# A change to a kernel

A Trainium2 kernel in raw Bass. Each change is traced through the code before it is run; then its result is given, and at the end why.

## The inputs

From the reference program:

~~~python
D_MODEL = 1024
BATCH = 1
SEQ = 256
DEPTH = 2
N_EVEN = (DEPTH + 1) // 2
N_ODD = DEPTH // 2
DN_ALPHA = (2.0 * DEPTH) ** 0.25
DN_BETA = (8.0 * DEPTH) ** -0.25
LN_EPS = 1e-5
NEG = -1e30
Q_BLOCK = 128
GM_WIDTH = D_MODEL // 2
GM_GROUPS = 4
GM_GROUP_DIM = GM_WIDTH // GM_GROUPS
GM_CHUNK = 128
MLA_HEADS = 8
MLA_NOPE = 64
MLA_ROPE = 32
MLA_V = 64
MLA_Q_RANK = D_MODEL // 4
MLA_KV_RANK = D_MODEL // 8
ROPE_BASE = 10000.0
AB_IN = 2 * GM_WIDTH + MLA_Q_RANK + MLA_KV_RANK + MLA_ROPE
AB_MIX = GM_WIDTH + MLA_HEADS * MLA_V
AB_SPLITS = (GM_WIDTH, 2 * GM_WIDTH, 2 * GM_WIDTH + MLA_Q_RANK,
             2 * GM_WIDTH + MLA_Q_RANK + MLA_KV_RANK)
NSA_HEADS = 16
NSA_GROUPS = 2
NSA_HPG = NSA_HEADS // NSA_GROUPS
NSA_DH = 64
NSA_CMP_LEN = 32
NSA_CMP_STRIDE = 16
NSA_CMP_HIDDEN = 256
NSA_SEL_LEN = 64
NSA_TOPK = 8
NSA_SEL_QBLOCK = 64
NSA_WINDOW = 512
NSA_BRANCHES = 3
NSA_KV = NSA_GROUPS * NSA_DH
C_MIX = NSA_HEADS * NSA_DH
NSA_FORCE = 1e4
MOE_GROUPS = 4
TOP_K = 2
def setup_inputs(seed=0):
    out = dict(first_inputs(seed))
    for name, value in second_inputs(seed + 1).items():
        if name != "x":
            out[name + "_2"] = value
    return out
def setup_inputs(seed=0):
    import zlib
    import numpy as np
    out = dict(_drawn_inputs(seed))
    spreads = {}
    factors = {'ab_gm_ln_b': 3.218,
     'ab_mla_q_norm': 4.335,
     'c_gate_b': 2.726,
     'mlstm_b_i_2': 45.608,
     'mlstm_norm_w_2': 3.019,
     'norm_xattn_w_2': 8.0,
     'norm_mem_w_2': 3.113,
     'norm_final_w_2': 8.411}
    for name, (base, spread) in spreads.items():
        noise = np.random.default_rng([zlib.crc32(name.encode()), seed]).standard_normal(out[name].shape)
        drawn = base * np.exp(spread * noise) if base else spread * noise
        out[name] = __import__('jax').numpy.asarray(drawn.astype(out[name].dtype))
    for name, factor in factors.items():
        out[name] = (out[name] * factor).astype(out[name].dtype)
    return out
~~~

## The kernel

This version passes the check below. Parts that the changes do not touch are left out, as marked.

~~~python
import math
from contextlib import ExitStack
import numpy as np
import concourse.bass as bass
from concourse import mybir
F32 = mybir.dt.float32
F32R = mybir.dt.float32r
I32 = mybir.dt.int32
U32 = mybir.dt.uint32
ALU = mybir.AluOpType
ACT = mybir.ActivationFunctionType
AX_X = mybir.AxisListType.X
P = 128
TOK = 256
TT = TOK // P
D = 1024
KD = D // P
# ... lines 18 to 24 left out
RMS_EPS = 1e-6
class Signal:
    def __init__(self, sem):
        self.sem, self.count, self.base = sem, 0, 0
    def up(self, n=1):
        self.count += n
        return self.sem, n
    def at(self, n):
        assert n > 0
        return self.sem, self.base + n
    def now(self):
        return self.sem, self.count
class WeightRing:
# ... lines 38 to 54 left out
    def next(self, src, split=False):
# ... lines 56 to 63 left out
    def take(self, pe, src):
        tile = self.next(src)
        pe.wait_ge(*tile.landed)
        return tile.whole
class Tile:
# ... lines 69 to 74 left out
    def round_high(self, act):
# ... lines 76 to 78 left out
        self.ring.nc.scalar.activation(self.high, self.whole, ACT.Copy).then_inc(self.ring.high_ready, 1)
    def leave_low(self, dve):
        dve.wait_ge(self.ring.high_ready, self.s + 1)
        self.ring.nc.vector.tensor_tensor(self.low, self.whole, self.high.bitcast(F32), ALU.subtract).then_inc(self.ring.split_ready, 1)
# ... lines 83 to 91 left out
    return nc.tensor.matmul(out, ll, rh, start=False, stop=stop)
def k_tiles(w):
    return w.rearrange("(k p) n -> p k n", p=P)
class Core:
    def __init__(self, nc, ctx):
# ... lines 97 to 103 stand in the diff
        times = self.names[name] = self.names.get(name, 0) + 1
        return (ctx or self.ctx).enter_context(
            self.nc.sbuf_tensor(name if times == 1 else f"{name}_{times}", shape, dt))
    def sb_twice(self, name, shape, ctx=None):
# ... lines 108 to 112 left out
    def new_sem(self, name):
        return self.ctx.enter_context(self.nc.semaphore(name))
    def sig(self, name):
        if name not in self.signals:
            self.signals[name] = Signal(self.new_sem(name))
        return self.signals[name]
    def link(self, eng, ins):
# ... lines 120 to 122 left out
        eng.wait_ge(*s.now())
    def dve(self, ins):
        self.link(self.nc.vector, ins)
    def act(self, ins):
# ... lines 127 to 136 stand in the diff
            pe.wait_ge(s.sem, total)
        @self.block.scalar
        def _(act):
            act.drain().then_inc(*s.up())
            act.wait_ge(s.sem, total)
        @self.block.vector
# ... lines 143 to 152 stand in the diff
    nc = c.nc
    c.ident = c.sb("ident", [P, P])
    c.tri01 = c.sb("tri01", [P, P])
    c.ones = c.sb("ones", [P, P])
    c.S, c.S_rounded = c.sb_twice("scores", [P, 2, 8, TOK])
    c.PT, c.PT_rounded = c.sb_twice("probs_turned", [P, 2, 512])
    c.diag = c.PT[:, :, :].rearrange("p j (t n) -> p j t n", n=P)[:, :, 0:TT]
    c.scaled = c.S[:, :, :, :].rearrange("p a b t -> p (a b t)")[:, 0:TT * D].rearrange("p (t d) -> p t d", d=D)
    c.neg_max, c.row_sum = c.sb("neg_max", [P, 2, 8]), c.sb("row_sum", [P, 2, 8])
    c.recip = c.sb("recip", [P, 8])
    c.stats, c.rstd = c.sb("norm_stats", [P, 4, 8, 2]), c.sb("norm_rstd", [P, 4, 8, 1])
    c.var, c.newton = c.sb("norm_var", [P, 4, 8, 1]), c.sb("norm_newton", [P, 8, 1])
    c.bn = c.sb("norm_parts", [P, 8, 2, 6])
    c.gain, c.bias = c.sb("gain", [P, D]), c.sb("bias", [P, D])
    c.mask = c.sb("mask", [P, TOK])
    c.x = c.sb("x", [P, TT, D])
    c.xT, xl = c.sb_twice("xT", [P, KD, TOK])
    c.spare_x, c.xh = c.sb_twice("xT_high", [P, KD, TOK])
    c.xl = xl
    c.xs = (c.xh[:, :, :], xl[:, :, :])
    c.psum = c.ctx.enter_context(nc.psum_tensor("psum", [P, 8, 512], F32))
# ... lines 174 to 188 left out
    def _(act):
        act.dma_start(c.x[:, :, :], c.arg["x"][0].rearrange("(t p) d -> p t d", p=P)).then_inc(*x_landed.up(16))
        act.wait_ge(*x_landed.now())
# ... lines 192 to 195 left out
    def _(pool):
        for dst, src in items:
            pool.dma_start(dst, src, allow_slow_non_contiguous=True).then_inc(*landed.up(16))
def load_params(c, items):
    landed = c.sig("params_landed")
    @c.block.scalar
    def _(act):
        for dst, src in items:
            act.dma_start(dst, src, allow_slow_non_contiguous=True).then_inc(*landed.up(16))
        act.wait_ge(*landed.now())
def bcast(v, n=P):
    return v.partition_broadcast(n)
def transpose_stage(c, groups, join=True, before=None):
    nc = c.nc
    turned, copied = c.sig("blocks_turned"), {"act": c.sig("turned_copied_act"), "dve": c.sig("turned_copied_dve"),
                                              "both": c.sig("turned_split")}
    high = c.sig("turned_high")
    @c.block.tensor
    def _(pe):
        for g, (ins, dst, who) in enumerate(groups):
# ... lines 216 to 222 left out
            last.then_inc(*turned.up())
    def copies(eng, name, copy):
        for g, (ins, dst, who) in enumerate(groups):
# ... lines 226 to 233 left out
            eng.wait_ge(*turned.at(g + 1))
            copy(dst, src).then_inc(*copied[name].up())
    @c.block.scalar
    def _(act):
        copies(act, "act", lambda d, s: nc.scalar.activation(d, s, ACT.Copy))
    @c.block.vector
    def _(dve):
        copies(dve, "dve", nc.vector.tensor_copy)
    if join:
        c.join()
def split_copy(c, name, eng, dst, src, ready, high, done):
    hi, lo = dst
    if name == "act":
        eng.wait_ge(*ready)
        c.nc.scalar.activation(hi, src, ACT.Copy).then_inc(*high.up())
    else:
        done_now = done.up()
        eng.wait_ge(high.sem, high.base + done.count - done.base)
        c.nc.vector.tensor_tensor(lo, src, hi.bitcast(F32), ALU.subtract).then_inc(*done_now)
def rows_to_columns(c, src, dst, n, join=True):
# ... lines 254 to 263 left out
def norm_stage(c, items, join=True, done=None):
    nc = c.nc
    stats = c.stats
# ... lines 267 to 269 left out
        for j, it in enumerate(items):
# ... lines 271 to 281 left out
                    nc.vector.tensor_tensor_reduce(it["dst"][:, i, :], s, s, 1.0 / w, 0.0, ALU.mult,
                                                   ALU.add, m[:, i, 1:2])
            dve.drain()
            nc.vector.tensor_scalar(c.var[:, j, 0:n, :], m[:, 0:n, 1:2], it["eps"], None, ALU.add).then_inc(*have_stats.up())
    @c.block.scalar
    def _(act):
        for j, it in enumerate(items):
            n = it["src"].shape[1]
            act.wait_ge(*have_stats.at(j + 1))
            nc.scalar.activation(c.rstd[:, j, 0:n, :], c.var[:, j, 0:n, :], ACT.Sqrt).then_inc(*have_rstd.up())
    @c.block.vector
    def _(dve):
        for j, it in enumerate(items):
            if it["kind"] == "ln":
                for i in range(it["src"].shape[1]):
                    nc.vector.scalar_tensor_tensor(it["dst"][:, i, :], it["src"][:, i, :], stats[:, j, i, 0:1],
                                                   it["gain"], ALU.subtract, ALU.mult)
        for j, it in enumerate(items):
# ... lines 300 to 305 left out
                    last = nc.vector.scalar_tensor_tensor(dst, dst, r, it["bias"], ALU.mult, ALU.add)
# ... lines 307 to 309 left out
                    last = nc.vector.scalar_tensor_tensor(dst, src, r, it["gain"], ALU.mult, ALU.mult)
# ... lines 311 to 315 left out
def inverse_root(c, r, v, h):
    nc = c.nc
    nc.vector.drain()
    c.dve(nc.vector.reciprocal(r, r))
    c.dve(nc.vector.tensor_tensor(h, r, r, ALU.mult))
    c.dve(nc.vector.tensor_tensor(h, h, v, ALU.mult))
    c.dve(nc.vector.tensor_scalar(h, h, -0.5, 1.5, ALU.mult, ALU.add))
    c.dve(nc.vector.tensor_tensor(r, r, h, ALU.mult))
def rms_scales(c, j, src, gain, y, landed):
    nc = c.nc
    summed, rooted, ready = c.sig(f"squares_summed_{j}"), c.sig(f"rms_root_{j}"), c.sig(f"rms_diagonal_{j}")
    ss, var, r = c.stats[:, j, 0:TT, 0:1], c.var[:, j, 0:TT, :], c.rstd[:, j, 0:TT, :]
    @c.block.scalar
    def _(act):
        if landed is not None:
            act.wait_ge(*landed)
        for t in range(TT):
            junk = c.psum[:, 4 * j + 2 * t:4 * j + 2 * t + 2, :].rearrange("p a b -> p (a b)")
            nc.scalar.activation(junk, src[:, t, :], ACT.Square, accum_out=c.stats[:, j, t, 0:1])
        act.drain().then_inc(*summed.up())
    @c.block.vector
    def _(dve):
        if landed is not None:
            dve.wait_ge(*landed)
        for t in range(TT):
            nc.vector.tensor_tensor(y[:, t, :], src[:, t, :], gain, ALU.mult)
        dve.wait_ge(*summed.now())
        nc.vector.tensor_scalar(var, ss, 1.0 / D, RMS_EPS, ALU.mult, ALU.add).then_inc(*rooted.up())
    @c.block.scalar
    def _(act):
        act.wait_ge(*rooted.now())
        nc.scalar.activation(r, var, ACT.Sqrt).then_inc(*rooted.up())
    @c.block.vector
    def _(dve):
        dve.wait_ge(*rooted.now())
        inverse_root(c, r, var, c.newton[:, 0:TT, :])
        for t in range(TT):
            nc.vector.tensor_scalar(c.diag[:, j, t, :], c.ident[:, :], c.rstd[:, j, t, :], None, ALU.mult)
        dve.drain().then_inc(*ready.up())
def rms_columns(c, parts, join=True):
    nc = c.nc
    turned, high, done = c.sig("rms_turned"), c.sig("rms_high"), c.sig("rms_split")
# ... lines 358 to 360 left out
    def _(pe):
        for g, (j, y, dst, k0, t) in enumerate(groups):
            pe.wait_ge(*c.sig(f"rms_diagonal_{j}").now())
            for i in range(4):
                last = nc.tensor.matmul(c.psum[:, bank(g), i * P:(i + 1) * P], y[:, t, (k0 + i) * P:(k0 + i + 1) * P],
                                        c.diag[:, j, t, :], start=True, stop=True)
            last.then_inc(*turned.up())
    def copies(eng, which, copy):
        for g, (j, y, dst, k0, t) in enumerate(groups):
            at = lambda d: d[:, k0:k0 + 4, t * P:(t + 1) * P]
            result = c.psum[:, bank(g), :].rearrange("p (k t) -> p k t", k=4)
            if isinstance(dst, tuple):
                split_copy(c, ("act", "dve")[which], eng, tuple(at(d) for d in dst), result, turned.at(g + 1), high, done)
            elif g % 2 == which:
                eng.wait_ge(*turned.at(g + 1))
                copy(at(dst), result)
    @c.block.scalar
    def _(act):
        copies(act, 0, lambda d, s: nc.scalar.activation(d, s, ACT.Copy))
    @c.block.vector
    def _(dve):
        copies(dve, 1, nc.vector.tensor_copy)
# ... lines 383 to 386 left out
        self.xT, self.w, self.n0, self.width, self.who, self.take = xT, w, n0, width, who, take
# ... lines 388 to 392 left out
        src = k_tiles(self.w)[:, :, self.n0:self.n0 + self.width]
# ... lines 394 to 396 left out
        self.ready = (c.ring.used, self.tiles[-1].n + 1)
# ... lines 398 to 432 left out
class Own:
    def __init__(self, fill, who, take):
        self.fill, self.who, self.take, self.tiles = fill, who, take, []
    def claim(self, c):
        c.own_products += 1
        self.ready = (c.sig("own_products").sem, c.own_products)
# ... lines 439 to 444 left out
        self.who, self.run = who, run
def split(eng, name, tiles):
    for tile in tiles:
        if tile.s is not None and name not in tile.split_by:
# ... lines 449 to 457 left out
    def _(act):
        split(act, "act", tiles)
    @c.block.vector
    def _(dve):
        split(dve, "dve", tiles)
def projection(c, jobs, join=True, then=None):
    taken = {"act": c.sig("results_taken_act"), "dve": c.sig("results_taken_dve")}
    order, jobs = jobs, [x for x in jobs if not isinstance(x, Step)]
# ... lines 466 to 468 left out
    def _(pe):
        for j, job in enumerate(jobs):
            if j >= 4:
                w0 = jobs[j - 4].who
                pe.wait_ge(*taken[w0].at(sum(x.who == w0 for x in jobs[:j - 3])))
            job.multiply(c, pe, j % 4)
    def takes(eng, name):
        for job in order:
# ... lines 477 to 483 left out
            if job.who == name:
                eng.wait_ge(*job.ready)
                job.take(job.out(c, j % 4)).then_inc(*taken[name].up())
    @c.block.scalar
    def _(act):
        takes(act, "act")
    @c.block.vector
    def _(dve):
        takes(dve, "dve")
    if join:
# ... lines 494 to 504 stand in the diff
    probs, turned, copied = c.sig("probs_ready"), c.sig("probs_turned"), c.sig("turned_probs_copied")
    pv_group, written = c.sig("pv_group_done"), c.sig("outputs_written")
    kts = [t + 1 if causal else TT for t, _ in batches]
    quads = n // 4
    units = [(j, h) for j in range(len(batches)) for h in range(quads)]
    groups, of_unit = [], []
    for u, (j, h) in enumerate(units):
# ... lines 512 to 519 left out
    def _(pe):
        def scores(u):
            (j, h), nk = units[u], kts[units[u][0]] * P
            t, b = batches[j]
            if u >= 2:
                pe.wait_ge(*scaled.at(u - 1))
# ... lines 526 to 529 left out
        def turn(g):
# ... lines 531 to 537 left out
            last.then_inc(*turned.up())
# ... lines 539 to 563 left out
    def _(act):
        def exps(u, part):
            j, h = units[u]
            nk, parts = kts[j] * P, len(of_unit[u])
# ... lines 568 to 578 left out
        for u in range(len(units)):
            mine = of_unit[u]
            more = len(of_unit[u + 1]) if gated is None and u + 1 < len(units) else 0
            for x, g in enumerate(mine):
                act.wait_ge(*turned.at(g + 1))
                if g >= PTS:
                    act.wait_ge(*pv_group.at(g - PTS + 1))
                nc.scalar.activation(PT[g % PTS], c.psum[:, 4 + g % 2, :], ACT.Copy).then_inc(*copied.up())
# ... lines 587 to 591 left out
    def _(dve):
        def finish(u):
# ... lines 594 to 606 left out
            o = c.psum[:, 6 + u % 2, 0:4 * dv]
            dst = out(t, b)[:, 4 * h:4 * h + 4, :]
            if paired:
                rr = rr.rearrange("p (a b) -> p b a", a=2).unsqueeze(3).broadcast_to([P, 2, 2, dv])
                o = o.rearrange("p (b a d) -> p b a d", a=2, d=dv)
                dst = dst.rearrange("p (b a) d -> p b a d", a=2)
            else:
                rr = rr.unsqueeze(2).broadcast_to([P, 4, dv])
                o = o.rearrange("p (b d) -> p b d", d=dv)
# ... lines 616 to 622 stand in the diff
                dve.wait_ge(*turned.at(last_group[u - 4]))
            sc = c.psum[:, 2 * (u % 2):2 * (u % 2) + 2, :].rearrange("p a (b k) -> p (a b) k", b=2)[:, :, 0:nk]
            dst = S[:, u % 4, :, 0:nk]
            if gated is not None and nk == TOK:
                for i in range(4):
                    last = nc.vector.tensor_tensor_reduce(dst[:, i, :], sc[:, i, :], gated[0](t, nk)[:, i, :], scale, 0.0,
                                                          ALU.mult, ALU.add, row_sum[:, u % 4, i:i + 1])
                dve.drain().then_inc(*scaled.up())
                dve.wait_ge(*scaled.now())
                dve.drain().then_inc(*probs.up(len(of_unit[u])))
            elif gated is not None:
                nc.vector.scalar_tensor_tensor(dst, sc, scale, gated[0](t, nk), ALU.mult, ALU.mult).then_inc(*scaled.up())
                dve.wait_ge(*scaled.now())
                nc.vector.tensor_reduce(row_sum[:, u % 4, :], dst, AX_X, ALU.add).then_inc(*probs.up(len(of_unit[u])))
            elif signs[u] < 0:
                for i in range(4):
                    nc.vector.tensor_tensor_reduce(dst[:, i, :], sc[:, i, :], bias(t, h, nk)[:, i, :], -scale, 3e38,
                                                   ALU.add, ALU.min, neg_max[:, u % 4, i:i + 1])
                dve.drain().then_inc(*scaled.up())
                maxed.up()
                dve.drain().then_inc(maxed.sem, 1)
            else:
                if bias is None:
                    nc.vector.tensor_scalar(dst, sc, scale, None, ALU.mult).then_inc(*scaled.up())
                else:
# ... lines 648 to 659 stand in the diff
MLA_H, MLA_NOPE, MLA_ROPE, MLA_V = 8, 64, 32, 64
MLA_QK = MLA_NOPE + MLA_ROPE
MLA_QR, MLA_KVR = 256, 128
ROPE_BASE = 10000.0
def causal_bias(c):
    def bias(t, h, nk):
        m = c.mask[:, TOK - nk:TOK]
        return m.unsqueeze(1).broadcast_to([P, 4, nk])
# ... lines 668 to 673 left out
def post_norm(c, columns=True):
# ... lines 675 to 677 left out
    def _(dve):
        dve.wait_ge(*landed)
    norm_stage(c, [dict(src=c.x[:, :, :], dst=c.x[:, :, :], kind="ln", eps=LN_EPS, gain=c.gain[:, :],
                        bias=c.bias[:, :])], join=False, done=done)
# ... lines 682 to 697 left out
def ab_mixer(c, cat, ctx, ahead):
    nc, arg = c.nc, c.arg
    sb = lambda name, shape, dt=F32: c.sb("ab_" + name, shape, dt, ctx)
    half = MLA_ROPE // 2
    u, v = sb("u", [P, TT, GM_W]), sb("v", [P, TT, GM_W])
    low = sb("low", [P, TT, MLA_QR + MLA_KVR + MLA_ROPE])
# ... lines 704 to 738 left out
    def _(dve):
# ... lines 740 to 742 left out
        dve.wait_ge(*c.sig("mixer_params_landed").now())
# ... lines 744 to 760 left out
    def _(act):
        act.wait_ge(*angles.at(1))
        nc.scalar.activation(trig[:, :, :, :], ang[:, :, :, :], ACT.Sin)
    ws_turned, ws_masked = c.sig("spatial_turned"), c.sig("spatial_masked")
    @c.block.tensor
    def _(pe):
        ws = c.ring.take(pe, arg["ab_gm_ws"][0].rearrange("g t s -> t g s"))
        for g in range(GM_G):
            last = nc.tensor.transpose(c.psum[:, 0, g * P:(g + 1) * P], ws[:, g, :], c.ident[:, :])
        last.then_inc(c.ring.used, 1)
        c.ws_tile = c.ring.tiles
    @c.block.vector
    def _(dve):
        dve.wait_ge(c.ring.used, c.ws_tile)
        nc.vector.tensor_tensor(wsT[:, :, :], c.psum[:, 0, :].rearrange("p (g t) -> p g t", g=GM_G),
                                c.tri01[:, :].unsqueeze(1).broadcast_to([P, GM_G, P]), ALU.mult)
    norm_stage(c, [
        dict(src=v[:, :, :], dst=v[:, :, :], kind="ln", eps=LN_EPS, gain=gm_g[:, :], bias=gm_b[:, :]),
        dict(src=low[:, :, 0:MLA_QR], dst=lown[:, :, 0:MLA_QR], kind="rms", eps=LN_EPS, gain=low_g[:, 0:MLA_QR], bias=None),
        dict(src=low[:, :, MLA_QR:MLA_QR + MLA_KVR], dst=lown[:, :, MLA_QR:], kind="rms", eps=LN_EPS,
             gain=low_g[:, MLA_QR:], bias=None)])
    rows_to_columns(c, lown, lowT, 3)
    mixed = c.sig("spatial_mixed")
    @c.block.tensor
    def _(pe):
        for t in range(TT):
            for g in range(GM_G):
                last = nc.tensor.matmul(c.psum[:, t, g * P:(g + 1) * P], wsT[:, g, :], v[:, t, g * P:(g + 1) * P],
                                        start=True, stop=True)
            last.then_inc(*mixed.up())
    @c.block.vector
    def _(dve):
        for t in range(TT):
            dve.wait_ge(*mixed.at(t + 1))
            for g in range(GM_G):
                s = slice(g * P, (g + 1) * P)
                nc.vector.scalar_tensor_tensor(cat[:, t, s], c.psum[:, t, s], bs[:, g:g + 1], u[:, t, s],
                                               ALU.add, ALU.mult)
# ... lines 799 to 827 left out
    attention(c, [(t, 0) for t in range(TT)], MLA_H, MLA_V, ahead=ahead(),
              q=lambda t, b, i: qT[0:MLA_QK, i, t * P:(t + 1) * P], k=lambda b, i, nk: kT[0:MLA_QK, i, 0:nk],
              v=lambda b, i, s: vrow[:, s, i * MLA_V:i * MLA_V + P],
              out=lambda t, b: cat[:, t, GM_W:].rearrange("p (h d) -> p h d", h=MLA_H),
              scale=MLA_QK ** -0.5, bias=causal_bias(c), paired=False)
NSA_H, NSA_G, NSA_D = 16, 2, 64
# ... lines 834 to 841 left out
    sb = lambda name, shape, dt=F32: c.sb("c_" + name, shape, dt, ctx)
# ... lines 843 to 879 left out
    at = lambda i: C_MIX + i * NSA_KV
    def spread(i, copy):
        def take(r):
            for g in range(NSA_G):
                for a in range(2):
                    last = copy(kvT[a * 64:(a + 1) * 64, i, g, :], r[g * 64:(g + 1) * 64, 0, :])
            return last
        return take
    parts = (c.xh[:, :, :], input_lows[:, :, :].rearrange("p t (k s) -> p (t k) s", s=TOK))
    high = c.sig("input_high")
# ... lines 890 to 950 left out
    def _(act):
        act.wait_ge(c.ring.used, c.cmp_tile)
        for i in range(2):
            last = nc.scalar.activation(hid[:, i], c.psum[:, 2 * i:2 * i + 2, 0:NSA_G * NCMP], ACT.Gelu_apprx_tanh)
        act.drain().then_inc(*squashed.up())
        act.wait_ge(*built.at(3))
        nc.scalar.activation(gates[:, :, :], gates[:, :, :], ACT.Sigmoid)
    @c.block.vector
    def _(dve):
        dve.wait_ge(*compressed.at(3))
        nc.vector.tensor_copy(kc[0:64, :], c.psum[0:64, 4, 0:NSA_G * NCMP])
        nc.vector.tensor_copy(kc[64:128, :], c.psum[64:128, 5, 0:NSA_G * NCMP])
        for g in range(NSA_G):
            nc.vector.tensor_copy(vc[:, g, :], c.psum[0:NCMP, 6 + g, 0:NSA_D])
# ... lines 965 to 996 left out
    def _(act):
        act.wait_ge(*in_exp.at(1))
        nc.scalar.activation(sc[:, :, :, :], sc[:, :, :, :], ACT.Exp).then_inc(*exped.up())
    turned, copied, out_ready, taken = c.sig("cmp_turned"), c.sig("cmp_copied"), c.sig("cmp_out"), c.sig("cmp_taken")
# ... lines 1001 to 1035 left out
        at = (branch + 1) * 16 + g * 8 + 4 * h
# ... lines 1037 to 1039 left out
        at = slice(g * 512 + h * 256, g * 512 + (h + 1) * 256)
# ... lines 1041 to 1043 left out
    attention(c, [(t, (branch, g)) for g in range(NSA_G) for branch in range(2) for t in (1, 0)], NSA_HPG, NSA_D,
              q=lambda t, b, i: qT[(i % 2) * 64:(i % 2) * 64 + 64, b[1] * 4 + i // 2, t * P:(t + 1) * P],
              k=lambda b, i, nk: kvT[(i % 2) * 64:(i % 2) * 64 + 64, branches[b[0]][0], b[1], 0:nk],
              v=lambda b, i, s: branches[b[0]][1][:, s, b[1] * NSA_D:b[1] * NSA_D + P],
              out=lambda t, b: branches[b[0]][2][:, t, b[1] * 512:(b[1] + 1) * 512].rearrange("p (h d) -> p h d", h=8),
              scale=NSA_D ** -0.5, bias=causal_bias(c), ahead=ahead(), weight=gate, then=add)
# ... lines 1050 to 1099 left out
        high, low = ring.high(s0 + tile - p0, 2, D), ring.low(tile, 2, D)
# ... lines 1101 to 1198 left out
    ready = c.sig("router_logits")
# ... lines 1200 to 1209 left out
    def _(dve):
        dve.wait_ge(*c.sig("router_params_landed").now())
        dve.wait_ge(*ready.at(1))
        if again is not None:
            m = again.shape[2]
            nc.vector.tensor_tensor(again, c.psum[:, 0:TT, 0:m], br[:, 0:m].unsqueeze(1).broadcast_to([P, TT, m]), ALU.add)
        c.dve(nc.vector.tensor_tensor(logits, c.psum[:, 0:TT, 0:n], br.unsqueeze(1).broadcast_to([P, TT, n]), ALU.add))
# ... lines 1217 to 1227 left out
        self.xh, self.xl = parts[:, 0], parts[:, 1]
# ... lines 1229 to 1231 left out
        self.window_low, self.turned = c.sig("window_low_ready"), c.sig("hidden_turned")
# ... lines 1233 to 1247 left out
    def up(self, j):
        return self.gate(j) + 1
# ... lines 1250 to 1257 left out
        psum = c.psum
# ... lines 1259 to 1272 left out
        def third(j, between=None):
# ... lines 1274 to 1311 left out
        before = q - HIGHS if q >= HIGHS else q - HIGHS + 3 * self.chunks - self.per
# ... lines 1313 to 1321 left out
        last = self.chunks - 1
# ... lines 1323 to 1384 left out
        psum = c.psum
# ... lines 1386 to 1436 left out
        made = c.psum[:, 4:8, :].rearrange("p b (m t) -> p (b m) t", m=2)
# ... lines 1438 to 1451 left out
    def half(self, signal, h, i):
        first = 2 * self.chunks * i + self.base[signal] + 1
        return signal.sem, h + first
SLOTS = 2 * TOK
# ... lines 1456 to 1474 left out
        self.gate_made, self.rows_taken, self.turned = c.sig("small_gate_made"), c.sig("small_rows_taken"), c.sig("small_turned")
# ... lines 1476 to 1502 left out
        psum, (high, low) = self.c.psum, self.parts(x, a)
# ... lines 1504 to 1518 left out
        nc, psum = self.c.nc, self.c.psum
# ... lines 1520 to 1529 left out
        nc, psum = self.c.nc, self.c.psum
# ... lines 1531 to 1541 left out
        nc, psum = self.c.nc, self.c.psum
# ... lines 1543 to 1553 left out
        nc, psum = self.c.nc, self.c.psum
# ... lines 1555 to 1683 left out
        made = c.psum[:, 4 + 2 * ((n - 1) % 2):6 + 2 * ((n - 1) % 2), :].rearrange("p b (k s) -> p (b k) s", k=4)
# ... lines 1685 to 1695 left out
    high, low = flat(1), flat(2)
    rounded = c.sig("rows_high")
    @c.block.scalar
    def _(act):
        nc.scalar.activation(high, rows, ACT.Copy).then_inc(*rounded.up())
    @c.block.vector
    def _(dve):
        dve.wait_ge(*rounded.now())
        nc.vector.tensor_tensor(low, rows, high.bitcast(F32), ALU.subtract).then_inc(*c.sig("rows_split").up())
    return high, low
def sparse_experts(c, n, chunks, unroll, narrow, rows, oh, pw, gate, up, down, outT, alpha, ctx, params=(), meanwhile=None):
    nc, ring = c.nc, c.ring
    width = SLOTS + TOK
    ahead = chunks == 1
    sb = lambda name, shape, dt=F32: c.sb("e_" + name, shape, dt, ctx)
# ... lines 1711 to 1739 left out
    def _(pool):
        c.pool(nc.gpsimd.iota(iota_i, pattern=[[1, SLOTS]], base=0, channel_multiplier=0))
        nc.gpsimd.tensor_copy(iota, iota_i).then_inc(*iotas.up())
        nc.gpsimd.memset(xg[:, :, SLOTS:], 0.0)
# ... lines 1744 to 1819 left out
    def _(act):
        act.wait_ge(*spread_turned.now())
        nc.scalar.activation(spread[:, 0:2, :].rearrange("p s t -> p (s t)"), c.psum[:, 6, :], ACT.Copy).then_inc(spread_act.sem, 1)
        for k in range(1, KD, 2):
            act.wait_ge(*gathered.at(k + 1))
            nc.scalar.activation(xg[:, k, 0:SLOTS], c.psum[:, k, :], ACT.Copy)
# ... lines 1826 to 1855 left out
        sem, count = full(tile)
# ... lines 1857 to 1876 left out
        def _(pe):
            small.tensor(pe)
        @c.block.scalar
        def _(act):
            small.scalar(act)
        @c.block.vector
        def _(dve):
            small.vector(dve)
# ... lines 1885 to 1887 left out
        def _(pe):
            for e in range(n):
                by_width(pe, 0, e, lambda w: way.tensor(pe, e, lambda: pe.wait_ge(*nth(written, e, 0, 0)), spare) if w == narrow
                         else way.wide_tensor(pe, e, wide_x, spare))
# ... lines 1892 to 1928 left out
    mixed, slots_turned = c.sig("experts_mixed"), c.sig("slots_turned")
# ... lines 1930 to 1959 left out
    def _(act):
        for g in range(2 * (SLOTS // P)):
            s, h = g // 2, g % 2
            act.wait_ge(*slots_turned.at(g + 1))
            nc.scalar.activation(rows_high[:, s, h, :], c.psum[:, 4 + g % 4, :], ACT.Copy, scale=slot_w[:, s:s + 1]).then_inc(*slots_high.up())
# ... lines 1965 to 1986 left out
    def _(pool):
        c.nc.gpsimd.memset(wr[:, :, n:], 0.0).then_inc(*c.sig("router_padded").up())
    return wr, br
def route_hier(c, layer, params, ctx):
# ... lines 1991 to 2006 left out
    def _(pool):
        nc.gpsimd.iota(iota_i[:, :], pattern=[[1, 8]], base=0, channel_multiplier=0).then_inc(*iotas.up())
    @c.block.vector
    def _(dve):
        nc.vector.memset(g8[:, :, :], -3e38)
        dve.wait_ge(*iotas.now())
        nc.vector.tensor_copy(iota[:, :], iota_i[:, :])
        dve.drain()
# ... lines 2015 to 2049 left out
    def _(act):
        act.wait_ge(*c.sig("router_centred").at(1))
        nc.scalar.activation(eg[:, :, :], eg[:, :, :], ACT.Exp)
        nc.scalar.activation(behind[:, :, :], behind[:, :, :], ACT.Exp)
        act.drain().then_inc(*exped.up())
# ... lines 2055 to 2078 left out
ML_H, ML_D, FX_H, FX_D = 4, 64, 8, 64
ML_W, CF_W, FX_W = ML_H * ML_D, D // 4, FX_H * FX_D
ML_K, CF_K = 4, 31
# ... lines 2082 to 2094 left out
def adopt(jobs, claims):
    jobs = [x for x in jobs if isinstance(x, Job)]
    assert [(x.n0, x.width) for x in jobs] == [(x.n0, x.width) for x in claims]
    for job, other in zip(jobs, claims):
        job.tiles, job.kt, job.per, job.ready = other.tiles, other.kt, other.per, other.ready
def hybrid_buffers(c, layer, ctx):
    arg = c.arg
    sb = lambda name, shape, dt=F32: c.sb(f"h{layer}_" + name, shape, dt, ctx)
# ... lines 2103 to 2112 stand in the diff
    vo = sb("vo", [P, TT, 2 * ML_W])
    fq, fk, fv = sb("fq", [P, FX_H // 2, TOK]), sb("fk", [P, FX_H // 2, TOK]), sb("fv", [P, TT, FX_W + FX_D])
    gates, gb = sb("gates", [P, TT, 2 * ML_H + FX_H]), sb("gb", [P, 2 * ML_H + FX_H])
    norm_w, ln_w, ln_b = sb("norm_w", [P, ML_W]), sb("ln_w", [P, CF_W]), sb("ln_b", [P, CF_W])
    NH = ML_H + FX_H
    lf, ab, F, A = (sb(x, [P, TT, NH]) for x in ("lf", "ab", "F", "A"))
    dm = sb("dm", [P, ML_H * 3 * P])
    df = sb("df", [P, FX_H * 3 * P])
# ... lines 2121 to 2132 left out
def hybrid_mixer(c, layer, cat, buffers, claims, ahead):
    nc, arg = c.nc, c.arg
    NT, NH = 2 * ML_W // P, ML_H + FX_H
    qk_in, qk, cf_in, cf, sg, mw, mb, cw, cb, vo, fq, fk, fv, \
        gates, gb, norm_w, ln_w, ln_b, lf, ab, F, A, dm, df, mneg, floor = buffers
    def decay(buf, n, t):
        return buf[:, 0:n * P].rearrange("p (h k) -> p h k", h=n) if t == 0 else \
            buf[:, n * P:].rearrange("p (h k) -> p h k", h=n)
# ... lines 2141 to 2150 left out
    def take_edge(dst, g0, g1):
        def take(r):
            c.dve(nc.vector.tensor_copy(dst, r[:, :, 0:HV]))
            return nc.vector.tensor_copy(gates[:, :, g0:g1], r[:, :, HV:HV + g1 - g0])
        return take
    def gate_bias(dve):
        dve.wait_ge(*c.sig("mixer_params_landed").now())
# ... lines 2158 to 2160 left out
    def gate_logs(act):
        act.wait_ge(*abs_ready.at(1))
        c.act(nc.scalar.activation(ab[:, :, :], ab[:, :, :], ACT.Exp, scale=-1.0))
        nc.scalar.activation(ab[:, :, :], ab[:, :, :], ACT.Ln, bias=c.ones[:, 0:1]).then_inc(*log_ready.up())
    def log_forget(dve):
        dve.wait_ge(*log_ready.at(1))
        nc.vector.scalar_tensor_tensor(lf[:, :, :], zf, 0.0, ab[:, :, :], ALU.min, ALU.subtract).then_inc(*lf_ready.up())
# ... lines 2168 to 2176 left out
    def decay_rows(h0):
# ... lines 2178 to 2186 left out
        def take(r):
            for h in range(h0, h0 + 4):
                n, i, buf = (ML_H, h, dm) if h < ML_H else (FX_H, h - ML_H, df)
                pos = heads_position(i, n, True)
                for t in range(TT):
                    nk = (t + 1) * P
# ... lines 2193 to 2234 left out
    glu = [Step("dve", gate_glu)] + [Step("dve", taps_glu(k, min(k + 4, CF_K))) for k in range(0, CF_K, 4)]
    more = [
# ... lines 2237 to 2243 left out
    jobs = [
# ... lines 2245 to 2247 left out
        Cols(c.xs, w, 0, 256, "act", cp(qk_in[:, 0:2, pad:])),
        Step("act", gate_logs),
        Step("dve", log_forget),
        Cols(c.xs, w, 256, 256, "act", cp(qk_in[:, 2:4, pad:])),
        Own(sum_products, "dve", take_sums),
        Cols(c.xs, w, Z_GLU, 256, "act", cp(cf_in[:, :, cpad:])),
        decay_rows(0), decay_rows(4),
# ... lines 2255 to 2263 stand in the diff
    def _(pool):
        nc.gpsimd.memset(qk_in[:, :, 0:pad], 0.0)
        nc.gpsimd.memset(cf_in[:, :, 0:cpad], 0.0)
        nc.gpsimd.memset(fv[:, :, FX_W:], 0.0)
        pool.drain().then_inc(*padded.up())
# ... lines 2269 to 2302 stand in the diff
def cross_attention(c, layer, before, after):
    nc, arg = c.nc, c.arg
    with ExitStack() as ctx:
        sb = lambda name, shape, dt=F32: c.sb(f"x{layer}_" + name, shape, dt, ctx)
# ... lines 2307 to 2309 left out
        o, oT = sb("o", [P, TT, XA_W]), tuple(x[:, 0:XA_H, :] for x in c.xs)
# ... lines 2311 to 2326 left out
        attention(c, [(t, 0) for t in range(TT)], XA_H, XA_D, ahead=claim(c, jobs),
# ... lines 2328 to 2330 left out
                  scale=XA_D ** -0.5, bias=None, paired=False, causal=False)
# ... lines 2332 to 2341 left out
def dense_ffn(c, start):
    with ExitStack() as ctx:
        pre_norm(c, c.bias[:, :])
        c.join()
        claims, then = hybrid_claims(c, 1)
        stream_ffn(c, FFC, start, then, ctx)
    return claims
def flat_moe(c, layer):
    nc, arg = c.nc, c.arg
    with ExitStack() as ctx:
# ... lines 2352 to 2364 left out
        def _(dve):
            for t in range(TT):
                nc.vector.tensor_scalar(rows[:, t, :], c.scaled[:, t, :], c.rstd[:, 0, t, :], None, ALU.mult)
        @c.block.gpsimd
        def _(pool):
            nc.gpsimd.memset(zero[:, :], 0.0)
            nc.gpsimd.memset(wr[:, :, EXP2:], 0.0).then_inc(*c.sig("router_padded").up())
            nc.gpsimd.iota(iota_i[:, :], pattern=[[1, 8]], base=0, channel_multiplier=0)
        c.join()
        @c.block.vector
        def _(dve):
            nc.vector.tensor_copy(iota[:, :], iota_i[:, :])
            dve.drain()
# ... lines 2378 to 2393 left out
        def weigh(dve):
            nc.vector.tensor_tensor(e1[:, :, :], top[:, :, 1:2], top[:, :, 0:1], ALU.subtract).then_inc(*centred.up())
# ... lines 2396 to 2401 left out
        def _(act):
            act.wait_ge(*c.sig("router_centred").at(1))
            nc.scalar.activation(e1[:, :, :], e1[:, :, :], ACT.Exp).then_inc(*exped.up())
# ... lines 2405 to 2470 left out
def build(nc, arg, out):
    with ExitStack() as ctx:
# ... lines 2473 to 2478 left out
        def stages():
            for layer, mixer in enumerate((ab_mixer, nsa_mixer)):
                with ExitStack() as m:
                    cat = c.sb(f"cat{layer}", [P, TT, D], ctx=m)
# ... lines 2483 to 2499 left out
            for layer in range(DEPTH):
                with ExitStack() as m:
                    cat = c.sb(f"cat{2 + layer}", [P, TT, D], ctx=m)
                    gain = c.gain[:, :]
                    if layer == 0:
                        gain = cat[:, 0, :]
                        load_ahead(c, "gain_landed", [(gain, bcast(arg["norm_mix_w_2"][0]))])
                        post_norm(c, columns=False)
                    hybrid_params = hybrid_buffers(c, layer, m)
# ... lines 2509 to 2515 stand in the diff
                    dense.append(start)
                    return tiles
                cross_attention(c, layer, jobs, claim_dense if layer == 0 else None)
                if layer == 0:
# ... lines 2520 to 2525 left out
        stored, scaled = c.sig("result_stored"), c.sig("result_scaled")
        out_rows = out[0].rearrange("(t p) d -> p t d", p=P)
        @c.block.vector
        def _(dve):
            nc.vector.tensor_scalar(res[:, 0, :], res[:, 0, :], c.rstd[:, 0, 0, :], None, ALU.mult).then_inc(*scaled.up())
        @c.block.scalar
        def _(act):
            act.wait_ge(*c.sig("rms_diagonal_0").now())
            c.act(nc.scalar.activation(res[:, 1, :], res[:, 1, :], ACT.Copy, scale=c.rstd[:, 0, 1, :]))
            act.dma_start(out_rows[:, 1, :], res[:, 1, :]).then_inc(*stored.up(16))
            act.wait_ge(*scaled.at(1))
            act.dma_start(out_rows[:, 0, :], res[:, 0, :]).then_inc(*stored.up(16))
            act.wait_ge(*stored.now())
# ... lines 2539 to 2556 left out
~~~

## The check

Each version is built for the chip and then run in the instruction-level simulator with its race detector on. The run must end, and the outputs must be finite and agree with the reference within bounds. A version can fail by a data race, a semaphore race, a deadlock, NaN or inf, wrong values, a read of memory that it has not written, or a refusal by the build. The simulator fills memory that was never written with NaN and refuses most reads of bytes that still belong to an earlier tile.

## Change 1, to the kernel above

~~~diff
--- before.py
+++ after.py
@@ -97,7 +97,7 @@
         self.nc, self.ctx = nc, ctx
         self.signals = {}
         self.order = []
-        self.ended = 0
+        self.ended = {True: 0, False: 0}
         self.own_products = 0
         self.names = {}
     def sb(self, name, shape, dt=F32, ctx=None):
@@ -127,10 +127,10 @@
         self.link(self.nc.scalar, ins)
     def pool(self, ins):
         self.link(self.nc.gpsimd, ins)
-    def join(self):
-        s = self.sig("stage_ended")
-        self.ended += 1
-        total = 4 * self.ended
+    def join(self, pool=True):
+        s = self.sig("stage_ended" if pool else "stage_ended_without_pool")
+        self.ended[pool] += 1
+        total = (4 if pool else 3) * self.ended[pool]
         @self.block.tensor
         def _(pe):
             pe.drain().then_inc(*s.up())
@@ -143,10 +143,11 @@
         def _(dve):
             dve.drain().then_inc(*s.up())
             dve.wait_ge(s.sem, total)
-        @self.block.gpsimd
-        def _(pool):
-            pool.drain().then_inc(*s.up())
-            pool.wait_ge(s.sem, total)
+        if pool:
+            @self.block.gpsimd
+            def _(pool):
+                pool.drain().then_inc(*s.up())
+                pool.wait_ge(s.sem, total)
         for x in self.signals.values():
             x.base = x.count
 def constants(c):
@@ -494,11 +495,12 @@
         c.join()
 def heads_position(i, n, paired):
     return i // 4 * 4 + 2 * (i % 2) + i % 4 // 2 if paired else i
-def attention(c, batches, n, dv, q, k, v, out, scale, bias, paired=True, causal=True, gated=None, join=True, ahead=(), weight=None, then=None):
+def attention(c, batches, n, dv, q, k, v, out, scale, bias, paired=True, causal=True, gated=None, join=True, ahead=(), weight=None, then=None, between={}, third=None):
     nc = c.nc
     with ExitStack() as ctx:
-        third = c.sb("probs_third", [P, 512], ctx=ctx)
-    PT = [c.PT[:, 0, :], c.PT[:, 1, :], third[:, :]]
+        if third is None:
+            third = c.sb("probs_third", [P, 512], ctx=ctx)[:, :]
+    PT = [c.PT[:, 0, :], c.PT[:, 1, :], third]
     S = c.S[:, :, :, :].rearrange("p a (h b) t -> p (a h) b t", h=2)
     neg_max, row_sum = (x[:, :, :].rearrange("p a (h b) -> p (a h) b", h=2) for x in (c.neg_max, c.row_sum))
     scored, scaled, maxed = c.sig("scores_ready"), c.sig("scores_scaled"), c.sig("maxima_ready")
@@ -616,7 +618,8 @@
             nc.vector.tensor_tensor(dst, o, rr, ALU.mult).then_inc(*written.up())
             if then is not None:
                 then(dve, t, b, h, written)
-        for u, (j, h) in enumerate(units):
+        def prepare(u):
+            (j, h) = units[u]
             (t, b), nk = batches[j], kts[j] * P
             dve.wait_ge(*scored.at(u + 1))
             if u >= 4:
@@ -648,12 +651,15 @@
                     nc.vector.scalar_tensor_tensor(dst, sc, scale, bias(t, h, nk), ALU.mult, ALU.add).then_inc(*scaled.up())
                 dve.wait_ge(*scaled.now())
                 nc.vector.tensor_reduce(neg_max[:, u % 4, :], dst, AX_X, ALU.max, negate=True).then_inc(*maxed.up())
-            if u == len(units) - 1:
+        for x in range(len(units) + 3):
+            if x < len(units):
+                prepare(x)
+            if x == len(units) - 1:
                 split(dve, "dve", ahead)
-            if u >= 3:
-                finish(u - 3)
-        for u in range(max(0, len(units) - 3), len(units)):
-            finish(u)
+            if x >= 3:
+                finish(x - 3)
+            if x in between:
+                between[x](dve)
     if join:
         c.join()
 GM_W, GM_G = 512, 4
@@ -2103,10 +2109,11 @@
     NT = 2 * ML_W // P
     flat, at = c.S[:, :, :, :].rearrange("p a b t -> p (a b t)"), 0
     views = []
-    for n, width in ((NT, ML_K - 1 + TOK), (2, CF_K - 1 + TOK), (2, TOK)):
+    for n, width in ((NT, ML_K - 1 + TOK), (2, TOK)):
         views.append(flat[:, at:at + n * width].rearrange("p (n t) -> p n t", n=n))
         at += n * width
-    qk_in, cf_in, sg = views
+    qk_in, sg = views
+    cf_in = sb("cf_in", [P, 2, CF_K - 1 + TOK])
     qk, cf = sb("qk", [P, NT, TOK]), sb("cf", [P, 2, TOK])
     mw, mb = sb("mw", [P, NT, ML_K]), sb("mb", [P, NT])
     cw, cb = sb("cw", [P, 2, CF_K]), sb("cb", [P, 2])
@@ -2255,9 +2262,12 @@
         Cols(c.xs, w, Z_GLU + 256, 256, "act", lambda r: nc.scalar.activation(sg[:, :, :], r, ACT.Sigmoid)),
         decay_rows(8),
         Step("dve", decay_maxima), more[0], Step("dve", convolve_qk)] + (
-        glu[:2] + more[1:2] + glu[2:4] + more[2:3] + glu[4:5] + more[3:4] + glu[5:7] + more[4:6] + glu[7:8] + more[6:] + glu[8:])
+        glu[:2] + more[1:2] + glu[2:3] + more[2:3] + glu[3:4] + more[3:4] + glu[4:5] + more[4:])
     adopt(jobs, claims)
-    c.join()
+    c.join(pool=False)
+    @c.block.gpsimd
+    def _(pool):
+        pool.wait_ge(*c.sig("rms_turned").now())
     load_ahead(c, "gain_landed", [(c.bias[:, :], bcast(arg["norm_xattn_w_2"][layer])),
                                   (c.gain[:, :], bcast(arg["norm_mem_w_2"][layer]))])
     @c.block.gpsimd
@@ -2269,34 +2279,99 @@
     projection(c, jobs, join=False)
     c.join()
     half = lambda i: slice((i % 2) * 64, (i % 2) * 64 + 64)
-    hm = vo[:, :, 0:ML_W]
-    attention(c, [(t, 0) for t in range(TT)], ML_H, ML_D,
+    third = c.xT[:, 0:2, :].rearrange("p k t -> p (k t)")
+    attention(c, [(t, 0) for t in range(TT)], FX_H, FX_D,
+              q=lambda t, b, i: fq[half(i), i // 2, t * P:(t + 1) * P], k=lambda b, i, nk: fk[half(i), i // 2, 0:nk],
+              v=lambda b, i, s: fv[:, s, i * FX_D:i * FX_D + P],
+              out=lambda t, b: cat[:, t, ML_W + CF_W:].rearrange("p (h d) -> p h d", h=FX_H),
+              scale=1.0, bias=lambda t, h, nk: decay(df, FX_H, t)[:, 4 * h:4 * h + 4],
+              between={2: glu[5].run, 3: glu[6].run}, third=third)
+    og = vo[:, :, ML_W:]
+    @c.block.scalar
+    def _(act):
+        nc.scalar.activation(og, og, ACT.Sigmoid)
+    attention(c, [(t, 0) for t in range(TT)], ML_H, ML_D, ahead=ahead(),
               q=lambda t, b, i: qk[half(i), i // 2, t * P:(t + 1) * P], k=lambda b, i, nk: qk[half(i), 2 + i // 2, 0:nk],
               v=lambda b, i, s: vo[:, s, i * ML_D:i * ML_D + P],
               out=lambda t, b: cat[:, t, 0:ML_W].rearrange("p (h d) -> p h d", h=ML_H),
-              scale=ML_D ** -0.5, bias=None,
+              scale=ML_D ** -0.5, bias=None, between={2: glu[7].run, 3: glu[8].run}, third=third,
               gated=(lambda t, nk: decay(dm, ML_H, t), lambda t: floor[:, t, :]))
-    attention(c, [(t, 0) for t in range(TT)], FX_H, FX_D, ahead=ahead(),
-              q=lambda t, b, i: fq[half(i), i // 2, t * P:(t + 1) * P], k=lambda b, i, nk: fk[half(i), i // 2, 0:nk],
-              v=lambda b, i, s: fv[:, s, i * FX_D:i * FX_D + P],
-              out=lambda t, b: cat[:, t, ML_W + CF_W:].rearrange("p (h d) -> p h d", h=FX_H),
-              scale=1.0, bias=lambda t, h, nk: decay(df, FX_H, t)[:, 4 * h:4 * h + 4])
-    transpose_stage(c, [([cf[:, i, t * P:(t + 1) * P] for i in range(2)], cat[:, t, ML_W:ML_W + CF_W], "dve") for t in range(TT)])
-    og = vo[:, :, ML_W:]
-    norm_stage(c, [dict(src=cat[:, t, 0:ML_W].rearrange("p (h d) -> p h d", h=ML_H),
-                        dst=hm[:, t, :].rearrange("p (h d) -> p h d", h=ML_H), kind="rms", eps=RMS_EPS, gain=None, bias=None)
-                   for t in range(TT)] +
-               [dict(src=cat[:, :, ML_W:ML_W + CF_W], dst=cat[:, :, ML_W:ML_W + CF_W], kind="ln", eps=RMS_EPS,
-                     gain=ln_w[:, :], bias=ln_b[:, :])])
+    hybrid_tail(c, cat, cf, vo, norm_w, ln_w, ln_b)
+def hybrid_tail(c, cat, cf, vo, norm_w, ln_w, ln_b):
+    nc = c.nc
+    hm, og = vo[:, :, 0:ML_W], vo[:, :, ML_W:]
+    heads = lambda x: x.rearrange("p t (h d) -> p t h d", d=ML_D)
+    conf = cat[:, :, ML_W:ML_W + CF_W]
+    squares = c.scaled[:, 0, 0:TT * ML_W].rearrange("p (t d) -> p t d", t=TT)
+    NR = TT * ML_H + TT
+    var, rstd, newton = (x.rearrange("p j n a -> p (j n a)")[:, 0:NR] for x in (c.var[:, 0:2], c.rstd[:, 0:2], c.stats[:, 2:4]))
+    turned, squared, summed, rooted = c.sig("conv_turned"), c.sig("heads_squared"), c.sig("variances_ready"), c.sig("variance_roots")
+    normed, made, mixed = c.sig("conv_normed"), c.sig("conv_squashed"), c.sig("heads_mixed")
+    columns, high, low = c.sig("columns_turned"), c.sig("columns_high"), c.sig("columns_low")
+    order = (4, 6, 2, 0)
+    ready = {4: None, 6: None, 2: made, 0: mixed}
+    @c.block.tensor
+    def _(pe):
+        for t in range(TT):
+            for i in range(2):
+                last = nc.tensor.transpose(c.psum[:, t, i * P:(i + 1) * P], cf[:, i, t * P:(t + 1) * P], c.ident[:, :])
+            last.then_inc(*turned.up())
+        for x, k in enumerate(order):
+            if ready[k] is not None:
+                pe.wait_ge(*ready[k].at(1))
+            for j in range(2):
+                for t in range(TT):
+                    last = nc.tensor.transpose(c.psum[:, 4 + x, (2 * j + t) * P:(2 * j + t + 1) * P],
+                                               cat[:, t, (k + j) * P:(k + j + 1) * P], c.ident[:, :])
+            last.then_inc(*columns.up())
+    def result(x):
+        return c.psum[:, 4 + x, :].rearrange("p (k t) -> p k t", k=2)
     @c.block.scalar
     def _(act):
-        nc.scalar.activation(cat[:, :, ML_W:ML_W + CF_W], cat[:, :, ML_W:ML_W + CF_W], ACT.Silu)
-        nc.scalar.activation(og, og, ACT.Sigmoid).then_inc(*c.sig("output_gate").up())
+        def take(x):
+            act.wait_ge(*columns.at(x + 1))
+            nc.scalar.activation(c.xh[:, order[x]:order[x] + 2, :], result(x), ACT.Copy).then_inc(*high.up())
+        nc.scalar.activation(squares, cat[:, :, 0:ML_W], ACT.Square).then_inc(*squared.up())
+        take(0)
+        act.wait_ge(*summed.at(1))
+        nc.scalar.activation(rstd, var, ACT.Sqrt).then_inc(*rooted.up())
+        take(1)
+        act.wait_ge(*normed.at(1))
+        nc.scalar.activation(conf, conf, ACT.Silu).then_inc(*made.up())
+        take(2)
+        take(3)
     @c.block.vector
     def _(dve):
-        c.dve(nc.vector.tensor_tensor(hm, hm, norm_w[:, :].unsqueeze(1).broadcast_to([P, TT, ML_W]), ALU.mult))
-        dve.wait_ge(*c.sig("output_gate").at(1))
-        nc.vector.tensor_tensor(cat[:, :, 0:ML_W], hm, og, ALU.mult)
+        def take(x):
+            dve.wait_ge(*high.at(x + 1))
+            ks = slice(order[x], order[x] + 2)
+            nc.vector.tensor_tensor(c.xl[:, ks, :], result(x), c.xh[:, ks, :].bitcast(F32), ALU.subtract).then_inc(*low.up())
+        for t in range(TT):
+            dve.wait_ge(*turned.at(t + 1))
+            nc.vector.bn_stats(c.bn[:, t, 0, :], c.psum[:, t, 0:CF_W])
+        dve.drain()
+        for t in range(TT):
+            nc.vector.bn_aggr(c.stats[:, 0, t, :], c.bn[:, t, 0, :])
+        dve.wait_ge(*squared.at(1))
+        nc.vector.tensor_reduce(newton[:, 0:TT * ML_H], squares.rearrange("p t (h d) -> p (t h) d", d=ML_D), AX_X, ALU.add)
+        dve.drain()
+        nc.vector.tensor_scalar(var[:, TT * ML_H:], c.stats[:, 0, 0:TT, 1], RMS_EPS, None, ALU.add)
+        nc.vector.tensor_scalar(var[:, 0:TT * ML_H], newton[:, 0:TT * ML_H], 1.0 / ML_D, RMS_EPS, ALU.mult, ALU.add)
+        dve.drain().then_inc(*summed.up())
+        for t in range(TT):
+            nc.vector.scalar_tensor_tensor(conf[:, t, :], c.psum[:, t, 0:CF_W], c.stats[:, 0, t, 0:1], ln_w[:, :], ALU.subtract, ALU.mult)
+        nc.vector.tensor_tensor(hm, cat[:, :, 0:ML_W], norm_w[:, :].unsqueeze(1).broadcast_to([P, TT, ML_W]), ALU.mult)
+        dve.wait_ge(*rooted.at(1))
+        inverse_root(c, rstd, var, newton)
+        for t in range(TT):
+            at = TT * ML_H + t
+            last = nc.vector.scalar_tensor_tensor(conf[:, t, :], conf[:, t, :], rstd[:, at:at + 1], ln_b[:, :], ALU.mult, ALU.add)
+        dve.drain().then_inc(*normed.up())
+        c.dve(nc.vector.tensor_tensor(heads(hm), heads(hm), rstd[:, 0:TT * ML_H].rearrange("p (t h) -> p t h", t=TT).unsqueeze(3).broadcast_to(
+            [P, TT, ML_H, ML_D]), ALU.mult))
+        nc.vector.tensor_tensor(cat[:, :, 0:ML_W], hm, og, ALU.mult).then_inc(*mixed.up())
+        for x in range(4):
+            take(x)
     c.join()
 XA_H, XA_D = 4, 128
 XA_W = XA_H * XA_D
@@ -2509,7 +2584,6 @@
                     pre_norm(c, gain)
                     jobs = residual_jobs(c, c.xs, arg["w_out_2"][layer], 1.0)
                     hybrid_mixer(c, layer, cat, hybrid_params, claims, lambda: claim(c, jobs))
-                    rows_to_columns(c, cat, c.xs, KD)
                 dense = []
                 def claim_dense():
                     start, tiles = claim_dense_ffn(c)
~~~

### Trace

1. Hunks in order.
 - `join(pool=True)`: a second semaphore, `stage_ended_without_pool`, totalling 3 per call.
 - `attention`: new `between`, `third`; the DVE loop becomes `prepare` plus a loop of `len(units) + 3`.
 - `hybrid_buffers`: `cf_in` leaves `c.S` for its own tile.
 - Job list: `glu[5:]` leaves the projection.
 - `join(pool=False)`, then pool waits on `rms_turned`.
 - Attention order swapped, `third` in `c.xT[:, 0:2]`, sigmoid of `og` earlier.
 - `hybrid_tail` replaces transpose, norm and gating; it uses banks 0, 1, 4 to 7, and `xh`/`xl`.
 - `rows_to_columns` is removed.

2. Join counts. Full joins use `4 * self.ended[True]`. Partial joins use 3, then 6 in layer 1, on another semaphore. Each participating engine increments once before waiting. Bases move on every join; pool's later waits are built after that. The second partial join follows full joins, so no early increment meets the first wait. Closed.

3. What can pool now overtake? It writes `c.bias`, `c.gain`, and the pads of `qk_in`, `cf_in` and `fv`. `qk_in` is 4*259 = 1036 words at the front of `c.S`, which `c.scaled` shares. `rms_turned` is incremented by the last PE matmul of each group, and the wait uses `now()`, all groups. PE first waits on `rms_diagonal`, placed on `dve.drain()`, so the DVE products with `gain` are complete, as is the earlier DVE read of the gain and bias by `post_norm`. ACT and DVE may still be copying PSUM into `xh`/`xl`, which pool does not touch. The memsets follow the wait on the same queue. The printed accesses are ordered; `pre_norm`'s body is left out.

4. `gain_landed` is reused. Could the new 16s satisfy an old wait? DVE and ACT wait for the old gain before the diagonal exists, and pool issues after `rms_turned`. The next `rms_turned` increments lie beyond a full join that pool attends. Neither wait can be met by the other's increments.

5. Views of S. `views` now gives `qk_in` 1036 words and `sg` 512 words, 1548 of 4096. `cf_in` is 2*286*4 = 2288 bytes of its own; its pad comes from pool and its body from the `Z_GLU` job. The returned tuple is left out, but the names persist. The transient third tile of 2048 bytes disappears from these attentions, so by tile sizes alone growth at that point is 240 bytes; the total cannot be formed.

6. Tap list. `range(0, 31, 4)` gives 8 pieces, so `glu` has indices 0 to 8. The projection runs 0, 1, 2, 3, 4; the attentions run 5, 6, then 7, 8. Each is run once in order. `more` is taken as 0, 1, 2, 3, 4: so the `Job` order checked by `adopt` stays. The body of `taps_glu` is left out; any relative wait in it cannot be judged.

7. DVE loop, 4 units (FX): x=0, 1 prepare; x=2 prepare, tap 5; x=3 prepare, split, `finish(0)`, tap 6; x=4, 5, 6 finish 1, 2, 3. With 2 units: x=0 prepare; x=1 prepare and split; x=2 tap 7; x=3 `finish(0)`, tap 8; x=4 `finish(1)`. Both `between` keys are reached, and finish order equals the old one. Taps read `cf_in` and write `cf`, neither now inside `c.S`.

8. `ahead` moves to the gated call. DVE waits for `high_ready` at x=1. With two units no score bank is reused and outputs take banks 6 and 7, so PE needs no `finish` beforehand; both `prepare` calls have been issued. Where ACT rounds in this call is left out. Even after its copies, those depend only on `probs`, already given, plus PE. No cycle shows.

9. `third`: `c.xT[:, 0:2, :]` is 2*256 = 512 words, F32. It shares memory with `xl`, whose projection readers ended at the full join. The tail writes `xl` only after the second attention's join. Its first write is ACT's turned copy before PE reads it.

10. `og` in place. Head 3's v slice is columns 192 to 320 of `vo`, so PE reads 64 columns of `og` (256 to 320). Is that against the sigmoid? PE's use of v needs PT, copied by ACT after the sigmoid on the same queue; the Trainium skill gives ACT a strict FIFO, and `copied` fires on the later instruction's completion. The extra columns lie outside the 256 columns of `o` and are finite. The first attention does not use `vo`. This closes on the `copied` chain.

11. Tail on PE and PSUM. Banks 0 and 1 take the `cf` transposes, then 4, 5, 6, 7 take k = 4, 6, 2, 0. DVE reads bank t after `turned.at(t + 1)`. ACT reads bank 4+x after `columns.at(x + 1)`; DVE reads it after `high.at(x + 1)`. No bank is rewritten, and PE is always past it. The Trainium skill's bank-and-quadrant rule in the PSUM page is thus kept. Block (2j + t) matches `p (k t)` with k=2.

12. Tail cycle check. ACT: squares, take 0, wait `summed`, root, take 1, wait `normed`, Silu, takes 2 and 3. DVE needs `turned`, `squared`, then gives `summed`; `rooted` then gives `normed` and `mixed`, and its takes come last. PE waits `made`, then `mixed`. All have an earlier producer, so this progresses.

13. Tail data. NR = 10. `var` and `rstd` are 10 of 16 words; `newton` is stats row 2, clear of row 0. Drains separate `bn_stats` from `bn_aggr`, sums from scaling, and scaling from `summed`. `inverse_root` starts with a drain before `conf` and `hm` are reread. The Vector page warns that its pipeline flush does not make a same-engine read-after-write safe; here explicit drains or `c.dve` waits stand between. Writing `cat[:, :, 0:256]` follows `squared`, so ACT's reading is over.

14. Values. Squares reduce in (t h) order, matching the `rstd` broadcast; 1/64 plus epsilon is the head RMS. Convolution gets variance plus `RMS_EPS`, then `ln_w`, `ln_b`, Silu, as before. Multiplying by `norm_w` before the root commutes. Columns 512 to 1023 come from FX; order (4, 6, 2, 0) fills all eight `xs` blocks, high then low. Each DVE instruction has one PSUM input at most.

15. Weighing. No printed line gives a certain failure. Leftover risks are the hidden `taps_glu` body, hidden ACT splitting in a gated call, and space. The riskiest new access is pool's pad memset over `c.scaled`, closed by `pool.wait_ge(*c.sig("rms_turned").now())`. The forecast is that the version should pass.

Verdict before the run: it passes the check (chance of passing: 79 in 100).

### Result

The version passed the check. It also gave the right result on a Trainium2 chip.

## Why change 1 passed

A near version failed with a semaphore race:

~~~text
SemaphoreRace: Pool (I-18448) increments semaphore 114:stage_ended from 116 to 117 and is not ordered after Activation (I-18156)'s wait for it >= 116, which can be met by PE (I-17501) (incremented it to 113), DVE (I-17509) (incremented it to 116) and also by DVE (I-17509) (incremented it to 116) and this update: on hardware the wait may pass after either.
~~~

From that version to this one:

~~~diff
--- before.py
+++ after.py
@@ -98,5 +98,5 @@
         self.signals = {}
         self.order = []
-        self.ended = 0
+        self.ended = {True: 0, False: 0}
         self.own_products = 0
         self.names = {}
@@ -129,7 +129,7 @@
         self.link(self.nc.gpsimd, ins)
     def join(self, pool=True):
-        s = self.sig("stage_ended")
-        self.ended += 1
-        total = 4 * self.ended
+        s = self.sig("stage_ended" if pool else "stage_ended_without_pool")
+        self.ended[pool] += 1
+        total = (4 if pool else 3) * self.ended[pool]
         @self.block.tensor
         def _(pe):
@@ -138,5 +138,5 @@
         @self.block.scalar
         def _(act):
-            act.drain().then_inc(*s.up(1 if pool else 2))
+            act.drain().then_inc(*s.up())
             act.wait_ge(s.sem, total)
         @self.block.vector
@@ -2266,9 +2266,11 @@
     adopt(jobs, claims)
     c.join(pool=False)
+    @c.block.gpsimd
+    def _(pool):
+        pool.wait_ge(*c.sig("rms_turned").now())
     load_ahead(c, "gain_landed", [(c.bias[:, :], bcast(arg["norm_xattn_w_2"][layer])),
                                   (c.gain[:, :], bcast(arg["norm_mem_w_2"][layer]))])
     @c.block.gpsimd
     def _(pool):
-        pool.wait_ge(*c.sig("rms_turned").now())
         nc.gpsimd.memset(qk_in[:, :, 0:pad], 0.0)
         nc.gpsimd.memset(cf_in[:, :, 0:cpad], 0.0)
~~~

The place most open to failure is the new join that Pool skips. Pool can reach its drain for the next full join while the other engines are still at the skipped one.

In the near version both kinds of join used `s = self.sig("stage_ended")`. ACT supplied the missing fourth count through `s.up(1 if pool else 2)`. The total 116 is 4 * 29. Pool never waited for 116, so its increment "from 116 to 117" is "not ordered after" Activation's wait for >= 116. That increment, belonging to the next full join, could stand in for one that the wait needs. Pool's wait on `rms_turned` does not help: those increments come before the join.

Here `self.sig("stage_ended" if pool else "stage_ended_without_pool")` keeps Pool off the three-engine semaphore, and `(4 if pool else 3) * self.ended[pool]` gives totals 3 and 6. On `stage_ended`, Pool has waited for each earlier total before it increments again. The three engines pass full joins between the two partial ones, so counts 4 to 6 come after every wait for 3.

The rule, that an increment which a wait did not count, and which could stand in for one that the wait needs, must be ordered after that wait or after the increments that it counted, fits the message.

Moving the `rms_turned` wait ahead of `load_ahead` guards gain and bias; the near run's message does not test that.

The trace in hindsight. The forecast was right. Step 2 decided it: the separate semaphore with totals 3 and 6, and full joins in between. It did not spell out Pool's early increment of `stage_ended`, which the message now shows. Step 3 closed Pool's early writes through `rms_turned`. Recounted: `qk_in` 1036 words, with `sg` 1548 of 4096, `cf_in` 2288 bytes, NR 10, units 4 and 2. Step 3 in part and step 4 lean on the left-out `pre_norm` and `load_ahead` bodies; steps 6 and 8 leave the bodies of `taps_glu` and the ACT splitting open. The pass settles those doubts and space for the checker, and the chip run gave the right result.

To carry over. When one engine is dropped from a counted barrier, check whether its increment for the next full barrier is ordered after neither the others' wait at the skipped one nor the increments that this wait counts. A replacement count from another engine keeps the total but does not order that increment.
